# A change to a kernel

A Trainium2 kernel in Tile. Each change is traced through the code before it is run; then its result is given, and at the end why.

## The inputs

From the reference program:

~~~python
D_MODEL = 1024
BATCH = 1
SEQ = 512
DEPTH = 2
CHUNK = 64
Q_BLOCK = 128
N_MIXERS = 2
ATTN_HEADS = 8
ATTN_HEAD_DIM = 64
ATTN_WIDTH = ATTN_HEADS * 2 * ATTN_HEAD_DIM
ROPE_DIM = ATTN_HEAD_DIM // 4
ROPE_THETA = 500000.0
CONV_WIDTH = 3
CONV_CH = D_MODEL
D_FF = -(-8 * D_MODEL // (3 * 256)) * 256
ALPHA = (2 * DEPTH) ** 0.25
BETA = (8 * DEPTH) ** -0.25
N_ATTN_LAYERS = (DEPTH + 1) // 2
N_CONV_LAYERS = DEPTH // 2
LN_EPS = 1e-5
NEG_INF = -1e30
DEPTH_2 = 1
N_HEADS_ATTN = 8
N_KV_HEADS = 2
HEAD_DIM_ATTN = 64
ATTN_GROUP = N_HEADS_ATTN // N_KV_HEADS
WINDOW = 128
ATTN_BLOCK = WINDOW
N_REL_BUCKETS = 32
REL_MAX_DISTANCE = 128
N_HEADS_MLSTM = 4
HEAD_DIM_MLSTM = 128
MLSTM_CHUNK = 64
CONV_WIDTH_2 = 5
ATTN_Q_W = N_HEADS_ATTN * HEAD_DIM_ATTN
ATTN_KV_W = N_KV_HEADS * HEAD_DIM_ATTN
MLSTM_W = N_HEADS_MLSTM * HEAD_DIM_MLSTM
MLSTM_GATE_W = 2 * 2 * N_HEADS_MLSTM
MERGE_W = 2 * D_MODEL
D_IN_PROJ = sum(IN_SPLITS)
N_GROUPS = 4
EXPERTS_PER_GROUP = 8
TOP_K_EXPERT = 2
def setup_inputs(seed=0):
    out = dict(first_inputs(seed))
    for name, value in second_inputs(seed + 1).items():
        if name != "x":
            out[name + "_2"] = value
    return out
def setup_inputs(seed=0):
    import zlib
    import numpy as np
    out = dict(_drawn_inputs(seed))
    spreads = {}
    factors = {'attn_lambda_q2': 5.712,
     'attn_subln_g': 2.909,
     'norm1_g_2': 3.376,
     'attn_q_gain_2': 6.664,
     'attn_k_gain_2': 7.375,
     'attn_sink_2': 8.0,
     'mlstm_conv_b_2': 18.733,
     'mlstm_out_gain_2': 4.933,
     'merge_b_2': 7.072,
     'norm2_g_2': 2.704,
     'b_router_group_2': 3.343,
     'b_router_expert_2': 3.149}
    for name, (base, spread) in spreads.items():
        noise = np.random.default_rng([zlib.crc32(name.encode()), seed]).standard_normal(out[name].shape)
        drawn = base * np.exp(spread * noise) if base else spread * noise
        out[name] = __import__('jax').numpy.asarray(drawn.astype(out[name].dtype))
    for name, factor in factors.items():
        out[name] = (out[name] * factor).astype(out[name].dtype)
    return out
~~~

## The kernel

This version passes the check below. Parts that the changes do not touch are left out, as marked.

~~~python
import math
from contextlib import ExitStack
from itertools import chain, islice
import concourse.bass as bass
import concourse.tile as tile
from concourse import mybir
from concourse._compat import with_exitstack
F32 = mybir.dt.float32
F32R = mybir.dt.float32r
BF16 = mybir.dt.bfloat16
I32 = mybir.dt.int32
U32 = mybir.dt.uint32
# ... lines 13 to 18 left out
P = 128
T = 512
NT = T // P
D = 1024
KD = D // P
# ... lines 24 to 28 left out
NEG = -1e30
# ... lines 30 to 33 left out
def blocks_kernel(ctx: ExitStack, tc: tile.TileContext, a, out):
# ... lines 35 to 45 left out
    ring = dense.enter_context(tc.tile_pool(name="ring", bufs=2))
    def pbank(tag, name="pb"):
        return psum.tile([P, T], F32, tag=tag, name=name)
    def split(hi, lo, src):
        act.activation(hi, src, AF.Copy)
        dve.tensor_tensor(out=lo, in0=src, in1=hi.bitcast(F32), op=ALU.subtract)
    class Weights:
        def __init__(self):
            self.plan, self.raw, self.parts, self.n = [], {}, {}, 0
        def add(self, src, kt, cols, gain=None):
            self.plan.append((src, kt, cols, gain))
        def load(self, i):
            if i < len(self.plan) and i not in self.raw:
                src, kt, cols, gain = self.plan[i]
                raw = ring.tile([P, kt, cols], F32, tag="raw", name="raw")
                if callable(src):
                    src(raw)
                else:
                    for k0, k1 in ((0, kt // 2), (kt // 2, kt)) if i == 0 else ((0, kt),):
                        nc.sync.dma_start(raw[:, k0:k1], src[k0 * P:k1 * P].rearrange("(k p) c -> p k c", p=P))
                if gain is not None:
                    nc.gpsimd.tensor_tensor(out=raw, in0=raw, in1=gain().unsqueeze(2).to_broadcast([P, kt, cols]),
                                            op=ALU.mult)
                self.raw[i] = raw
        def prepare(self, i):
            if i < len(self.plan) and i not in self.parts:
                self.load(i)
                src, kt, cols, _ = self.plan[i]
                hi = ring.tile([P, kt, cols], F32R, tag="whi", name="whi")
                lo = ring.tile([P, kt, cols], F32R, tag="wlo", name="wlo")
                hk = (kt + 1) // 2
                for k0, k1 in ((0, hk), (hk, kt))[:kt]:
                    split(hi[:, k0:k1], lo[:, k0:k1], self.raw[i][:, k0:k1])
                self.parts[i] = (hi, lo)
        def get(self):
            i = self.n
            self.n += 1
            self.prepare(i)
            self.load(i + 1)
            self.prepare(i + 1)
            self.load(i + 2)
            return self.parts.pop(i)
    W = Weights()
    def weave(*streams):
        live = [[0, n, g] for g, n in streams]
        while live:
            e = min(live, key=lambda e: e[0] / e[1])
            e[0] += 1
            if next(e[2], live) is live:
                live.remove(e)
    def run(gen):
        for _ in gen:
            pass
    def mm3(ps, ah, al, bh, bl, start, stop):
        pe.matmul(ps, al, bh, start=start, stop=False)
        pe.matmul(ps, ah, bl, start=False, stop=False)
        pe.matmul(ps, ah, bh, start=False, stop=stop)
    def rsqrt(dst, src, n, eps, scale=1.0):
        h = small.tile([P, n], F32, tag="rs_v", name="rs_v")
        dve.tensor_scalar(out=h, in0=src, scalar1=0.5 * scale, scalar2=0.5 * eps, op0=ALU.mult, op1=ALU.add)
        newton(dst, h, n)
    def newton(dst, h, n):
# ... lines 108 to 112 left out
        for _ in range(3):
# ... lines 114 to 129 left out
    def to_T_half(xt, src, t, g):
        ps = psum.tile([P, 4, P], F32, tag="m", name="tp")
        for j in range(4):
            pe.transpose(ps[:, j, :], src[:, j * P:(j + 1) * P], ident)
        split(xt[0][:, 4 * g:4 * g + 4, t * P:(t + 1) * P],
              xt[1][:, 4 * g:4 * g + 4, t * P:(t + 1) * P], ps)
    def to_T(xt, src, t):
        for g in range(2):
            to_T_half(xt, src[:, g * 512:(g + 1) * 512], t, g)
    VEC = {}
    vecs = const.tile([P, P], F32, tag="vecs", name="vecs")
    def load_vectors(pool):
# ... lines 142 to 154 left out
        act.activation(vecs, vps, AF.Copy)
# ... lines 156 to 160 left out
    def make_bias(pool):
# ... lines 162 to 166 left out
        ps = pbank("m", "bps")
        pe.matmul(ps[0:8], tab, oh, start=True, stop=True)
        sb = pool.tile([8, T], F32, tag="pr1", name="sb")
        act.activation(sb, ps[0:8], AF.Copy)
        nc.gpsimd.dma_start(bias_dram, sb)
    class Norm:
# ... lines 173 to 183 left out
        def tile(self, t):
            x, s = X[:, t, :], self.sums[:, t]
            nm = small.tile([P, 2], F32, tag="lnm", name="lnm")
            for i, c in enumerate((HALF_MEAN, 1.0)):
                dve.tensor_scalar(out=nm[:, i:i + 1], in0=s[:, 0:1], scalar1=s[:, 1:2], scalar2=-c / D,
                                  op0=ALU.add, op1=ALU.mult)
            ss = small.tile([P, 2], F32, tag="nss", name="nss")
            for hh in range(2):
                act.activation(self.scr, x[:, hh * 512:(hh + 1) * 512], AF.Square, scale=HALF_MEAN,
                               bias=nm[:, 0:1], accum_out=ss[:, hh:hh + 1])
            dve.scalar_tensor_tensor(out=x, in0=x, scalar=nm[:, 1:2], in1=self.g, op0=ALU.add, op1=ALU.mult)
            rs = rms_scale(ss, LN_EPS)
            dve.scalar_tensor_tensor(out=x, in0=x, scalar=rs, in1=self.b, op0=ALU.mult, op1=ALU.add)
    HALF_MEAN = (0.5 / D) ** 0.5
    def rms_half(t, hh, ss, scr):
        act.activation(scr, X[:, t, hh * 512:(hh + 1) * 512], AF.Square, scale=HALF_MEAN,
# ... lines 200 to 210 left out
    def plan_out(w, nk, first=None):
        for half, pp in enumerate(out_parts(nk)):
            for k0, kt in (first if half == 0 and first else pp):
                W.add(w[k0 * P:(k0 + kt) * P, half * 512:(half + 1) * 512], kt, 512)
    def out_half0(kh, kl, nk, fin, first=None):
        banks = [None] * NT
        seen = 0
        for k0, kt in first or out_parts(nk)[0]:
            wh, wl = W.get()
            for t in range(NT):
                if banks[t] is None:
                    banks[t] = pbank("g", "po")
                for k in range(kt):
                    mm3(banks[t], kh[:, k0 + k, t * P:(t + 1) * P], kl[:, k0 + k, t * P:(t + 1) * P],
                        wh[:, k, :], wl[:, k, :], seen + k == 0, seen + k == nk - 1)
                if seen + kt == nk:
                    fin(t, 0, banks[t])
                yield
            seen += kt
    def out_half1(kh, kl, nk, fin, done):
        pp = out_parts(nk)[1]
        banks = [None] * NT
        seen = 0
        for k0, kt in pp[:-2]:
            wh, wl = W.get()
            for t in range(NT):
                if banks[t] is None:
                    banks[t] = pbank("g", "po")
                for k in range(kt):
                    mm3(banks[t], kh[:, k0 + k, t * P:(t + 1) * P], kl[:, k0 + k, t * P:(t + 1) * P],
                        wh[:, k, :], wl[:, k, :], seen + k == 0, False)
                yield
            seen += kt
        ws = [(k0, kt) + W.get() for k0, kt in pp[-2:]]
        for t in range(NT):
            if banks[t] is None:
                banks[t] = pbank("g", "po")
            s = seen
            for k0, kt, wh, wl in ws:
                for k in range(kt):
                    mm3(banks[t], kh[:, k0 + k, t * P:(t + 1) * P], kl[:, k0 + k, t * P:(t + 1) * P],
                        wh[:, k, :], wl[:, k, :], s == 0, s == nk - 1)
                    s += 1
# ... lines 254 to 259 stand in the diff
            for evac, (wh, wl) in zip(evacs, ws):
                ps = psum.tile([P, 256], F32, tag="g", name="pq")
                for k in range(KD):
                    mm3(ps, xt[0][:, k, t * P:(t + 1) * P], xt[1][:, k, t * P:(t + 1) * P],
                        wh[:, k, :], wl[:, k, :], k == 0, k == KD - 1)
                evac(t, ps)
                yield
# ... lines 267 to 284 stand in the diff
        load_xt(t)
    with tc.tile_pool(name="att", bufs=2, side="right", reuse_waits="tile") as ap_, \
            tc.tile_pool(name="att1", bufs=1, side="right", reuse_waits="tile") as a1:
        V = a1.tile([P, NT, D], F32, tag="V", name="V")
        oT = (a1.tile([P, KD, T], F32R, tag="oh", name="oh"), a1.tile([P, KD, T], F32R, tag="ol", name="ol"))
        plan_out(a["attn_w_o"][0], KD, WO_FIRST)
        def rotary(x):
            v = x.rearrange("p t (c e) -> p t c e", e=64)
            x1, x2 = v[:, :, :, 0:8], v[:, :, :, 8:16]
            cc = rope[:, 0].unsqueeze(2).to_broadcast([P, NT, 4, 8])
            ss = rope[:, 1].unsqueeze(2).to_broadcast([P, NT, 4, 8])
            tmp = ap_.tile([P, 4, NT * 4, 8], F32, tag="pr1", name="rt")
            tmp = [tmp[:, i].rearrange("p (t c) e -> p t c e", c=4) for i in range(4)]
            for o, i0, i1 in ((0, x1, cc), (1, x2, ss), (2, x2, cc), (3, x1, ss)):
                dve.tensor_tensor(out=tmp[o], in0=i0, in1=i1, op=ALU.mult)
# ... lines 300 to 313 stand in the diff
                pe.transpose(ps[:, t * P:(t + 1) * P], qk[n, h // 2][:, t, h % 2 * P:(h % 2 + 1) * P], ident)
            return ps
        def head_start(h):
            kT = ap_.tile([P, 2, T], F32R, tag="kT", name="kT")
            qT = ap_.tile([P, 2, 2, T], F32R, tag="qT", name="qT")
            up, down = slice(0, 64), slice(64, P)
            ps = head_turned("k", h)
            for c, rows in enumerate((up, down)):
                split(kT[up, c], kT[down, c], ps[rows])
            ps = head_turned("q", h)
            for c, rows in enumerate((up, down)):
                split(qT[up, c, 0], qT[down, c, 0], ps[rows])
                split(qT[down, c, 1], qT[up, c, 1], ps[rows])
            return dict(kT=kT, qT=qT, o=ap_.tile([P, NT, P], F32, tag="o", name="o"),
                        ss=ap_.tile([P, NT], F32, tag="ss", name="ss"))
        def head_scores(u):
            t, qT, kT = u["t"], u["qT"], u["kT"]
            nk = (t + 1) * P
            mx = small.tile([P, 2], F32, tag="mx", name="mx")
            sm = small.tile([P, 2], F32, tag="sm", name="sm")
            S = []
            for c in range(2):
                s = pbank("m", "sc")
                for i in (1, 0):
                    pe.matmul(s[:, :nk], qT[:, c, i, t * P:(t + 1) * P], kT[:, c, :nk], start=i == 1, stop=i == 0)
                dve.memset(s[0:64, nk - 64:nk], NEG)
                dve.reduce_max(out=mx[:, c:c + 1], in_=s[:, :nk], axis=AX.X)
                S.append(s)
            dve.tensor_scalar(out=mx, in0=mx, scalar1=-0.125, scalar2=None, op0=ALU.mult)
            pr = [ap_.tile([P, T], F32, tag=f"pr{c}", name="pr") for c in range(2)]
            for c in range(2):
                act.activation(pr[c][:, :nk], S[c][:, :nk], AF.Exp, bias=mx[:, c:c + 1], scale=0.125,
# ... lines 346 to 354 left out
        def head_turn(u):
            pr, t = u["pr"], u["t"]
            nk = (t + 1) * P
            pt = pbank("m", "pta")
            for b in range(t + 1):
                pe.transpose(pt[:, b * P:(b + 1) * P], pr[:, b * P:(b + 1) * P], ident)
            u["aT"] = ap_.tile([P, T], F32, tag="aT", name="aT", bufs=1)
            act.activation(u["aT"][:, :nk], pt[:, :nk], AF.Copy)
        def head_values(u):
            h, t, rc, o, ss, aT = (u[n] for n in ("h", "t", "rc", "o", "ss", "aT"))
            po = pbank("m", "pov")
            for b in range(t + 1):
                pe.matmul(po[:, :P], aT[:, b * P:(b + 1) * P], V[:, b, h * P:(h + 1) * P],
                          start=b == 0, stop=b == t)
            act.activation(o[:, t, :], po[:, :P], AF.Copy, scale=rc[:, 0:1])
            act.activation(po[:, P:2 * P], po[:, :P], AF.Square, scale=rc[:, 0:1], accum_out=ss[:, t:t + 1])
# ... lines 371 to 377 left out
        def head_out(u, t0, t1):
            h, o, sl = u["h"], u["o"], slice(t0 * P, t1 * P)
            pt = pbank("m", "pto")
            for t in range(t0, t1):
                pe.transpose(pt[:, t * P:(t + 1) * P], o[:, t, :], ident)
            act.activation(oT[0][:, h, sl], pt[:, sl], AF.Copy, scale=gsub)
            dve.scalar_tensor_tensor(out=oT[1][:, h, sl], in0=pt[:, sl], scalar=gsub,
                                     in1=oT[0][:, h, sl].bitcast(F32), op0=ALU.mult, op1=ALU.subtract)
        def attend():
# ... lines 387 to 390 left out
            for i in range(n + 2):
                if i < n:
# ... lines 393 to 398 left out
                    yield
                if i > 1:
# ... lines 401 to 403 left out
                    yield
                if 0 < i <= n:
                    head_turn(units[i - 1])
                    yield
                if i - 3 in ends:
                    head_out(units[i - 3], *ends[i - 3])
            yield
            head_out(units[n - 1], *ends[n - 1])
        norm0 = Norm(a["ln1_g"][0], a["ln1_b"][0])
        gsub = a1.tile([P, 1], F32, tag="gsub", name="gsub")
        nc.sync.dma_start(gsub, a["attn_subln_g"].rearrange("a b -> b a"))
        rope = a1.tile([P, 2, NT, 8], F32, tag="rope", name="rope")
        nc.sync.dma_start(rope, a["c_rope"].rearrange("(t p) c e -> p c t e", p=P))
        lv = ap_.tile([P, 6, 64], F32, tag="pr1", name="lv")
        for i, n in enumerate(("q1", "k1", "q2", "k2")):
            nc.sync.dma_start(lv[:, i, :], bcast_rows(a["attn_lambda_" + n], 64))
        first_v = proj_v(0)
        for t in range(NT):
            split(xt[0][:, :, t * P:(t + 1) * P], xt[1][:, :, t * P:(t + 1) * P],
                  X[:, t, :].rearrange("p (k e) -> p k e", e=P))
            load_x(t)
            next(first_v)
        run(first_v)
        act.mul(gsub, gsub, 1.0 - LAM_INIT)
        lp = lv[:, 4:6]
        dve.tensor_tensor(out=lp, in0=lv[:, 0:4:2, :], in1=lv[:, 1:4:2, :], op=ALU.mult)
        lam2 = a1.tile([P, 2], F32, tag="lam2", name="lam2")
        dve.reduce_sum(out=lam2, in_=lp, axis=AX.X)
        act.activation(lam2, lam2, AF.Exp)
        nlam = a1.tile([P, 1], F32, tag="nlam", name="nlam")
        dve.tensor_tensor(out=nlam, in0=lam2[:, 1:2], in1=lam2[:, 0:1], op=ALU.subtract)
        dve.tensor_scalar(out=nlam, in0=nlam, scalar1=LAM_INIT, scalar2=None, op0=ALU.subtract)
        with tc.manual_schedule(engines={ET.PE}):
            run(proj_qk(0))
# ... lines 438 to 444 stand in the diff
        run(att)
        run(fill)
        xt = new_xt()
        def done0(t, xt=xt):
            norm0.tile(t)
            to_T(xt, X[:, t, :], t)
        run(out_half1(oT[0], oT[1], KD, norm0.residual, done0))
    def plan_cols(w, c0, n=256, gain=None):
        W.add(w[:, c0:c0 + n], KD, n, gain)
    def proj_T(xt, evac, nk=KD):
        wh, wl = W.get()
        for f in range(2):
            ps = pbank("g", "pT")
            for k in range(nk):
                mm3(ps, wh[:, k, f * P:(f + 1) * P], wl[:, k, f * P:(f + 1) * P],
                    xt[0][:, k], xt[1][:, k], k == 0, k == nk - 1)
            evac(f, ps)
            yield
    def proj_T_first(xt, *evacs):
        ws = [W.get() for _ in evacs]
        ps = [[pbank("g", "pT") for _ in range(2)] for _ in evacs]
        for h0, h1 in ((0, 256), (256, 512)):
            for c, (wh, wl) in enumerate(ws):
                for f in range(2):
                    for k in range(KD):
                        mm3(ps[c][f][:, h0:h1], wh[:, k, f * P:(f + 1) * P], wl[:, k, f * P:(f + 1) * P],
                            xt[0][:, k, h0:h1], xt[1][:, k, h0:h1], k == 0, k == KD - 1)
                    if h1 == 512:
# ... lines 473 to 478 left out
    def swiglu(l, xt, norm, done, prep=None):
        with tc.tile_pool(name="ffn", bufs=1, side="right", reuse_waits="tile") as fp, \
                tc.tile_pool(name="ffw", bufs=2, side="right", reuse_waits="tile") as fw:
            hh = fp.tile([P, KF, T], F32R, tag="hh", name="hh")
            hl = fp.tile([P, KF, T], F32R, tag="hl", name="hl")
            for c in range(KF // 2):
                sg = [fw.tile([P, T], F32, tag=f"sg{f}", name="sg", bufs=1) for f in range(2)]
                def gate(f, ps):
                    act.activation(sg[f], ps, AF.Silu)
# ... lines 488 to 490 left out
                if c == 0:
                    proj_T_first(xt, gate, up)
                else:
                    run(proj_T(xt, gate))
                    run(proj_T(xt, up))
            if prep is not None:
# ... lines 497 to 502 left out
    def done1(t, xt=xn):
        norm1.tile(t)
        to_T(xt, X[:, t, :], t)
# ... lines 506 to 509 left out
    swiglu(0, xt, norm1, done1)
    xt = xn
    with tc.tile_pool(name="cnv", bufs=1, side="right", reuse_waits="tile") as cp, \
            tc.tile_pool(name="cnw", bufs=2, side="right", reuse_waits="tile") as cw:
# ... lines 514 to 517 left out
        for c in range(4):
            cg = [cw.tile([P, T], F32, tag=f"cg{f}", name="cg") for f in range(2)]
            yy = [cw.tile([P, T], F32, tag=f"yy{f}", name="yy") for f in range(2)]
            def cgate(f, ps):
                act.activation(cg[f], ps, AF.Copy)
# ... lines 523 to 533 left out
            if c == 0:
                proj_T_first(xt, cgate, conv)
            else:
                run(proj_T(xt, cgate))
                run(proj_T(xt, conv))
            run(proj_T(xt, bgate))
        plan_ffn(1)
        norm2 = Norm(a["ln1_g"][1], a["ln1_b"][1])
        xt = new_xt()
        def done2(t, xt=xt):
            norm2.tile(t)
            to_T(xt, X[:, t, :], t)
        run(out_half0(yT[0], yT[1], KD, norm2.residual))
        run(out_half1(yT[0], yT[1], KD, norm2.residual, done2))
    norm3 = Norm(a["ln2_g"][1], a["ln2_b"][1])
    h1 = new_xt()
    nw = {}
    def prep3(pool):
        nw["pool"] = pool
    def done3(t, xt=h1):
        norm3.tile(t)
        pool = nw["pool"]
        scr = pool.tile([P, 512], F32, tag="sg0", name="scr", bufs=1)
        ss = small.tile([P, 2], F32, tag="nss", name="nss")
        for hh in range(2):
            rms_half(t, hh, ss, scr)
        rs = rms_scale(ss, RMS_EPS)
        for hh in range(2):
            y = pool.tile([P, 512], F32, tag=f"sg{hh}", name="h1", bufs=1)
            cs = slice(hh * 512, (hh + 1) * 512)
            act.activation(y, X[:, t, cs], AF.Copy, scale=rs)
            to_T_half(xt, y, t, hh)
    GATE_ROWS = ((0, 0), (32, 8), (64, 4), (96, 12))
    def gate_weights(dst):
        raw = ml.tile([P, KD, 16], F32, tag="gmr", name="gmr")
        nc.gpsimd.dma_start(raw, a["w_in_2"][0][:, 2816:2832].rearrange("(k p) c -> p k c", p=P))
        nc.gpsimd.memset(dst, 0.0)
        for col, src in GATE_ROWS:
            dve.tensor_copy(dst[:, :, col:col + 4], raw[:, :, src:src + 4])
    def plan_block2():
# ... lines 574 to 588 stand in the diff
                W.add(wb[:, 256 * c:256 * c + 256], 4, 256)
        plan_out(a["w_out_2"][0], KD)
    def norm1_gain():
        c = VEC["norm1_g_2"]
        return vecs[:, c:c + KD]
    plan_block2()
    swiglu(1, xt, norm3, done3, prep3)
    lnx.close()
    left = ctx.enter_context(ExitStack())
    ml = left.enter_context(tc.tile_pool(name="ml", bufs=1, side="right", reuse_waits="tile"))
    mid = ctx.enter_context(ExitStack())
    yp = mid.enter_context(tc.tile_pool(name="yp", bufs=1, reuse_waits="tile"))
    mq = ml.tile([P, 4, T], F32, tag="mq", name="mq")
    mk = ml.tile([P, 4, T], F32, tag="mk", name="mk")
    va_ = ml.tile([P, NT, 4, P + 1], F32, tag="mv", name="mv")
    nc.gpsimd.memset(va_[:, :, :, P:P + 1], 1.0)
    grow = ml.tile([P, T], F32, tag="grow", name="grow")
    om = ml.tile([P, NT, 512], F32, tag="om", name="om")
    yT = (yp.tile([P, 4, T], F32R, tag="yh", name="yh"), yp.tile([P, 4, T], F32R, tag="yl", name="yl"))
    wp = ctx.enter_context(ExitStack())
    w1 = wp.enter_context(tc.tile_pool(name="w1", bufs=1, side="right", reuse_waits="tile"))
    w2 = wp.enter_context(tc.tile_pool(name="w2", bufs=2, side="right", reuse_waits="tile"))
    wgain = w1.tile([P, 2], F32, tag="wgain", name="wgain")
    for i, key in enumerate(("attn_q_gain_2", "attn_k_gain_2")):
        nc.gpsimd.dma_start(wgain[:, i:i + 1], bass.AP(tensor=a[key].tensor, offset=a[key].offset,
                                                       ap=[[0, 2], [1, 64], [1, 1]]))
    dve.tensor_scalar(out=wgain[:, 0:1], in0=wgain[:, 0:1], scalar1=0.125, scalar2=None, op0=ALU.mult)
    sink = w1.tile([P, 8], F32, tag="sink", name="sink")
    nc.gpsimd.dma_start(sink, bcast_rows(a["attn_sink_2"], 8))
    bias = w1.tile([P, 8, 384], F32, tag="bias", name="bias")
    nc.gpsimd.dma_start(bias, bass.AP(tensor=bias_dram.tensor, offset=bias_dram.offset,
                                      ap=[[1, P], [T, 8], [1, 384]]))
    kT = w1.tile([P, 2, 2, T], F32R, tag="kT", name="kT")
    qa = w1.tile([P, NT, 512], F32, tag="qa", name="qa")
    kv = w1.tile([P, NT, 256], F32, tag="kv", name="kv")
    def head_norm(x, n):
        v = x.rearrange("p t (h e) -> p t h e", e=64)
        ss = w1.tile([P, NT, n], F32, tag="hss", name="hss")
        for t in range(NT):
            sq = w2.tile([P, n, 64], F32, tag="sb", name="sq")
            dve.tensor_tensor(out=sq, in0=v[:, t], in1=v[:, t], op=ALU.mult)
            dve.reduce_sum(out=ss[:, t], in_=sq, axis=AX.X)
        ssf = ss.rearrange("p t h -> p (t h)")
        rs = w1.tile([P, NT, n], F32, tag="hrs", name="hrs")
        rsqrt(rs.rearrange("p t h -> p (t h)"), ssf, NT * n, RMS_EPS, 1.0 / 64)
        for t in range(NT):
# ... lines 635 to 642 stand in the diff
        nc.gpsimd.memset(cw_[i][:, 0:2], 0.0)
        nc.gpsimd.memset(cw_[i][:, T + 2:T + 4], 0.0)
    hb = yp.tile([P, 24], F32, tag="hb", name="hb")
    dve.tensor_scalar(out=hb, in0=vecs[:, VEC["mlstm_conv_b_2"]:VEC["mlstm_conv_b_2"] + 24], scalar1=0.5,
                      scalar2=None, op0=ALU.mult)
    def proj_qk_m():
        for c in range(4):
            def conv5(f, ps):
                ch = 2 * c + f
                x = cw_[f]
                act.activation(x[:, 2:T + 2], ps, AF.Copy)
                y = w2.tile([P, T], F32, tag="cy", name="cy", bufs=1)
                dve.tensor_scalar(out=y, in0=x[:, 0:T], scalar1=vec("mlstm_conv_w_2", ch),
                                  scalar2=vec("mlstm_conv_b_2", ch), op0=ALU.mult, op1=ALU.add)
                for i in range(1, 5):
                    dve.scalar_tensor_tensor(out=y, in0=x[:, i:T + i], scalar=vec("mlstm_conv_w_2", 8 * i + ch),
                                             in1=y, op0=ALU.mult, op1=ALU.add)
                dst = (mq if ch < 4 else mk)[:, ch % 4, :]
                act.activation(dst, y, AF.Tanh, scale=0.5)
# ... lines 662 to 670 stand in the diff
        b = a["mlstm_gate_b_2"]
        for col, src in GATE_ROWS:
            nc.gpsimd.dma_start(gb_[col:col + 4], bass.AP(tensor=b.tensor, offset=b.offset + src,
                                                          ap=[[1, 4], [1, 1]]))
        gh, gl = W.get()
        ps = pbank("g", "pgm")
        for k in range(KD):
            mm3(ps, gh[:, k], gl[:, k], h1[0][:, k, :], h1[1][:, k, :], k == 0, k == KD - 1)
        act.activation(grow, ps, AF.Identity, bias=gb_)
        yield
    def window_attn():
        up, down = slice(0, 64), slice(64, P)
        def turn(x):
            ps = pbank("m", "wt")
            for t in range(NT):
                pe.transpose(ps[:, t * P:(t + 1) * P], x[:, t], ident)
            return ps
        def parts(dst, rows_hi, rows_lo, ps, rows, i):
            gain = wgain[rows, i:i + 1]
            act.activation(dst[rows_hi], ps[rows], AF.Copy, scale=gain)
            dve.scalar_tensor_tensor(out=dst[rows_lo], in0=ps[rows], scalar=gain, in1=dst[rows_hi].bitcast(F32),
                                     op0=ALU.mult, op1=ALU.subtract)
        ps = turn(kv[:, :, 0:P])
        for g, rows in enumerate((up, down)):
            parts(kT[:, g, 0], up, down, ps, rows, 1)
            parts(kT[:, g, 1], down, up, ps, rows, 1)
        yield
        def queries(i):
            ps = turn(qa[:, :, i * P:(i + 1) * P])
            qT = w2.tile([P, 2, T], F32R, tag="qT", name="qT")
            for j, rows in enumerate((up, down)):
# ... lines 702 to 704 left out
        yield
        units = [dict(t=t, g=i // 2, i=i) for i in range(4) for t in range(NT)]
        for n in range(len(units) + 1):
            if n < len(units):
# ... lines 709 to 713 left out
                yield
            if n > 0:
                yield from window_values(units[n - 1])
    def window_scores(u):
# ... lines 718 to 722 left out
        for j in range(2):
            s = pbank("m", "ws")
# ... lines 725 to 727 left out
            dve.tensor_tensor_reduce(out=sb[:, j, :nk], in0=s[:, :nk], in1=bias[:, h0 + j, 384 - off - nk:384 - off][:, ::-1],
                                     scale=1.0, scalar=NEG, op0=ALU.add, op1=ALU.max,
# ... lines 730 to 742 left out
    def window_values(u):
# ... lines 744 to 746 left out
        for j in range(2):
            pt = pbank("m", "wpt")
# ... lines 749 to 751 left out
            act.activation(p_[:, :nb * P], pt[:, :nb * P], AF.Copy)
            pT.append(p_)
        yield
        po = psum.tile([P, 2, 64], F32, tag="m", name="wpo")
        for j in range(2):
            for b in range(nb):
                pe.matmul(po[:, j, :], pT[j][:, b * P:(b + 1) * P], kv[:, lo + b, P + 64 * g:P + 64 * g + 64],
                          start=b == 0, stop=b == nb - 1)
        dve.tensor_tensor(out=ya[:, t, 64 * h0:64 * h0 + 128].rearrange("p (h e) -> p h e", e=64),
                          in0=po,
                          in1=u["rd"].unsqueeze(2).to_broadcast([P, 2, 64]), op=ALU.mult)
        yield
    def branch_T(y, scales=None):
        for i in range(4):
            ps = pbank("m", "btp")
            for t in range(NT):
                pe.transpose(ps[:, t * P:(t + 1) * P], y[:, t, i * P:(i + 1) * P], ident)
            if scales is None:
                split(yT[0][:, i, :], yT[1][:, i, :], ps)
            else:
                act.activation(yT[0][:, i, :], ps, AF.Copy, scale=scales(i))
                dve.scalar_tensor_tensor(out=yT[1][:, i, :], in0=ps, scalar=scales(i),
                                         in1=yT[0][:, i, :].bitcast(F32), op0=ALU.mult, op1=ALU.subtract)
            yield
    run(proj_attn())
    head_norm(qa, 8)
    head_norm(kv[:, :, 0:P], 2)
    ya = qa
    def gemms():
        yield from proj_qk_m()
        yield from proj_v_m()
# ... lines 783 to 795 stand in the diff
    m1 = mp.enter_context(tc.tile_pool(name="m1", bufs=1, side="right", reuse_waits="tile"))
    neg_dram = dram.tile([8, T], F32, name="neg_dram")
    acol = m1.tile([P, 10, 64], F32, tag="acol", name="acol")
    floor = m1.tile([P, NT, 64], F32, tag="floor", name="floor")
    tri = m1.tile([P, 2, P], F32, tag="tri", name="tri")
    nc.gpsimd.dma_start(tri, a["c_tri"].rearrange("c s t -> s c t"))
    PAIRS = [(0, 1), (1, 2), (2, 3), (0, 2), (1, 3), (0, 3)]
    FW, BW = slice(0, 4), slice(32, 36)
    def tl(t):
        return slice(t * P, (t + 1) * P)
    def gate_rows():
        gp = ExitStack()
        g1 = gp.enter_context(tc.tile_pool(name="g1", bufs=1, side="right", reuse_waits="tile"))
        z = grow[64:128]
        e = g1.tile([P, T], F32, tag="e", name="e")
        l = g1.tile([P, T], F32, tag="l", name="l")
        dve.scalar_tensor_tensor(out=e[64:128], in0=z, scalar=-1.0, in1=z, op0=ALU.mult, op1=ALU.max)
        act.activation(e[64:128], e[64:128], AF.Exp, scale=-1.0)
        act.activation(e[64:128], e[64:128], AF.Ln, bias=1.0)
        dve.scalar_tensor_tensor(out=l[64:128], in0=z, scalar=0.0, in1=e[64:128], op0=ALU.min, op1=ALU.subtract)
        lf = g1.tile([64, T], F32, tag="lf", name="lf")
        act.activation(lf, l[64:128], AF.Copy)
        L = g1.tile([64, T], F32, tag="L", name="L")
        M = g1.tile([64, T], F32, tag="M", name="M")
        one = g1.tile([64, P], F32, tag="one", name="one")
        zero = g1.tile([64, P], F32, tag="zero", name="zero")
        R = g1.tile([64, 6, P], F32, tag="R", name="R")
        for x, c in ((L, 0.0), (M, 0.0), (one, 1.0), (zero, 0.0), (R, 0.0)):
            nc.gpsimd.memset(x, c)
        yield
# ... lines 826 to 849 left out
        yield
# ... lines 851 to 858 left out
        for n, (lo, hi) in enumerate(PAIRS):
# ... lines 860 to 862 left out
        yield
        ps = psum.tile([P, 2, NT, 64], F32, tag="m", name="gps")
# ... lines 865 to 867 left out
        act.activation(acol[:, 0:4, :], ps[:, 0], AF.Copy)
        act.activation(floor, ps[:, 1], AF.Exp, scale=-1.0)
        ps = psum.tile([P, 6, 64], F32, tag="m", name="gps2")
        for n in range(6):
            pe.transpose(ps[:, n, :], R[:, n, :], ident[:64, :64])
        act.activation(acol[:, 4:10, :], ps, AF.Copy)
        gp.close()
        yield
    def mlstm_head(h):
# ... lines 877 to 888 left out
        yield
        prev = None
        for i in range(NT + 1):
            if i < NT:
# ... lines 893 to 914 left out
                yield
            if prev is not None:
                n, Qp = prev
                ov = psum.tile([P, 2, 256], F32, tag="m", name="ov")
                for j in range(n + 1):
                    pe.matmul(ov[:, 0, 0:P + 1], Qp[:, j, :], va_[:, j, h, :], start=j == 0, stop=j == n)
                for j in range(n, NT):
                    pe.matmul(ov[:, 1, 0:P + 1], Qp[:, j + 1, :], va_[:, j, h, :], start=j == n, stop=j == NT - 1)
# ... lines 923 to 927 left out
                act.activation(hh[:, n, :], ov[:, 0, 0:P], AF.Copy, scale=den[:, 0:1])
# ... lines 929 to 932 left out
                yield
# ... lines 934 to 936 left out
        for t in range(NT):
            o = om[:, t, h * P:(h + 1) * P]
            dve.scalar_tensor_tensor(out=o, in0=hh[:, t, :], scalar=rs[:, t:t + 1], in1=o,
                                     op0=ALU.mult, op1=ALU.mult)
        yield
# ... lines 942 to 946 left out
    def merge(i, out_cb):
        for c in range(4):
            def gate(f, ps):
                k = VEC["merge_b_2"] - VEC["mlstm_conv_b_2"] + 8 * i + 2 * c + f
                act.activation(tg[f], ps, AF.Tanh, scale=0.5, bias=hb[:, k:k + 1])
            yield from proj_T(h1, gate)
            yield from proj_T(yT, lambda f, ps: out_cb(2 * c + f, tg[f], ps), nk=4)
    def merge_a(d, g, ps):
        dve.scalar_tensor_tensor(out=ua[:, d, :], in0=g, scalar=1.0, in1=ps, op0=ALU.add, op1=ALU.mult)
    def mlstm():
        for h in range(4):
            yield from mlstm_head(h)
    weave((merge(0, merge_a), 16), (mlstm(), 40))
    run(branch_T(om, lambda i: vec("mlstm_out_gain_2", i)))
# ... lines 961 to 978 left out
    EXPERT_W = (("w_expert_gate_2", 4, DX), ("w_expert_up_2", 4, DX), ("w_expert_down_2", 2, D))
    pieces = {}
    NP2 = 4
    RING = [("pcs", "piece")] * 6 + [("ring", t) for t in ("raw", "raw", "whi", "whi", "wlo", "wlo")] \
        + [("pcs2", "piece")] * NP2
    pools = {"pcs": pcs, "ring": ring}
    PIECES = ((0, 0), (1, 0), (0, 1), (1, 1), (2, 0), (2, 1))
    def piece_tile(n, place):
        pool, tag = RING[place % len(RING)]
        _, rows, cols = EXPERT_W[PIECES[n % 6][0]]
        return pools[pool].tile([P, rows, cols], F32, tag=tag, name="piece", bufs=RING.count((pool, tag)))
    def piece_rows(w, rows, hh):
        return w[hh * rows * P:(hh + 1) * rows * P].rearrange("(p k) c -> p k c", p=P)
    def load_pieces(end):
        for n in range(sum(len(got) for got in pieces.values()), min(end, 6 * E_)):
            e, (i, hh) = n // 6, PIECES[n % 6]
            key, rows, _ = EXPERT_W[i]
# ... lines 996 to 1044 left out
    ss2 = [small.tile([P, 2], F32, tag="nss4", name="nss", bufs=4) for _ in range(NT)]
    xT = {}
    def turn_half(t, hh):
        xT[t, hh] = r2.tile([P, 4, P], F32, tag="xT", name="xT", bufs=3)
        ps = psum.tile([P, 4, P], F32, tag="m", name="rtp")
        for j in range(4):
            pe.transpose(ps[:, j, :], X[:, t, (4 * hh + j) * P:(4 * hh + j + 1) * P], ident)
        act.activation(xT[t, hh], ps, AF.Copy)
    def route(t):
# ... lines 1054 to 1075 left out
        for hh in range(2):
            cs = slice(hh * 512, (hh + 1) * 512)
            hf = r2.tile([P, 512], F32, tag="hf", name="hf", bufs=1)
            dve.scalar_tensor_tensor(out=hf, in0=X[:, t, cs], scalar=rs, in1=n2g[:, cs], op0=ALU.mult, op1=ALU.mult)
            split(*(h[:, t, cs].rearrange("p (k n) -> p n k", n=P) for h in (h2h, h2l)),
# ... lines 1081 to 1083 left out
    def one_hot(g, ts=slice(0, NT)):
# ... lines 1085 to 1094 left out
    def place(t):
# ... lines 1096 to 1099 left out
        one_hot(0, slice(t, t + 1))
        if t == 0:
            first.extend(psum.tile([P, 2, GRP * SLOTS], F32, tag="g", name="fst") for _ in range(4))
        oh = groups[0][0]
        for d in range(KD):
            for part, h in enumerate((h2l, h2h)):
                pe.matmul(first[d // 2][:, d % 2], h[:, t, d * P:(d + 1) * P], oh[:, t],
                          start=t + part + d % 2 == 0, stop=t == NT - 1 and part == 1 and d % 2 == 1)
# ... lines 1108 to 1112 left out
    wo2 = [W.get() for _ in range(2)]
    for t in range(NT):
        ps = pbank("m", "po")
        for i, (wh, wl) in enumerate(wo2):
            for k in range(4):
                kk = 4 * i + k
                mm3(ps, uT[0][:, kk, t * P:(t + 1) * P], uT[1][:, kk, t * P:(t + 1) * P],
                    wh[:, k, :], wl[:, k, :], kk == 0, kk == KD - 1)
# ... lines 1121 to 1138 left out
    for i, ps in enumerate(first):
        act.activation(groups[0][1][:, 2 * i:2 * i + 2, :], ps, AF.Copy)
# ... lines 1141 to 1165 left out
    for i, s_ in enumerate((s1, s2)):
# ... lines 1167 to 1172 left out
    act.activation(tw3[:, :, :, 0], tok.unsqueeze(2).to_broadcast([P, NT, E_]), AF.Copy)
    act.activation(tw[:, :, 3 * E_:], tok.unsqueeze(2), AF.Copy)
# ... lines 1175 to 1181 left out
    def gather(oh, xg, n, d0, d1):
        per = T // n
        for d in range(d0, d1, per):
            ps = psum.tile([P, per, n], F32, tag="m", name="gat")
            for i in range(per):
                cs = slice((d + i) * P, (d + i + 1) * P)
                for t in range(NT):
                    for part, h in enumerate((h2l, h2h)):
                        pe.matmul(ps[:, i, :], h[:, t, cs], oh[:, t], start=t == 0 and part == 0,
                                  stop=t == NT - 1 and part == 1)
            act.activation(xg[:, d:d + per, :], ps, AF.Copy)
    LOW, HIGH = slice(0, 64), slice(64, 128)
    def slot_rows(n, oh, wt, idx, w):
        ps = psum.tile([SLOTS, n, 4], F32, tag="m", name="sr")
# ... lines 1196 to 1200 left out
        act.activation(w, ps[:, :, 1], AF.Copy)
# ... lines 1202 to 1204 left out
    def group_rows(g):
# ... lines 1206 to 1210 left out
        up, low = slice(HALF, SLOTS), slice(0, HALF)
# ... lines 1212 to 1214 left out
    def quarter(i):
        return slice(i * HALF, (i + 1) * HALF)
# ... lines 1217 to 1224 left out
    def gate_up_few(gu, xs, pc_):
        zero = ident[0:HALF].bitcast(BF16)[:, 2 * HALF:].unsqueeze(1)
        pe.matmul(gu, zero[:, :, 0:P], zero[:, :, 0:P].to_broadcast([HALF, 4, P]), start=True, stop=False)
        for k in range(KD):
            st = dict(start=False, stop=k == KD - 1)
            for q in range(4):
                cs = slice(q % 2 * 256, q % 2 * 256 + 256)
                pe.matmul(gu[quarter(q), cs], xs(k)[:, 0:HALF],
                          pc_[(2 if q < 2 else 0) + k // 4][:, k % 4, cs], **st)
    def gate_up(e, xs):
        gu = pbank("g", "gu")
# ... lines 1236 to 1240 left out
    def activated(gu, w, s, st):
        act.activation(s, gu[HIGH], AF.Silu)
        for hh in range(2):
            cs = slice(hh * 256, hh * 256 + 256)
            dve.scalar_tensor_tensor(out=st[:, cs].rearrange("s (k n) -> s n k", k=2),
                                     in0=s[:, cs].rearrange("s (n k) -> s n k", k=2), scalar=w,
                                     in1=gu[LOW, cs].rearrange("s (n k) -> s n k", k=2), op0=ALU.mult, op1=ALU.mult)
        return st
    def turned(s, hT):
        ps = psum.tile([P, 4, SLOTS], F32, tag="m", name="htp")
        for f in range(4):
            pe.transpose(ps[:, f, :], s[:, f * P:(f + 1) * P], ident[LOW, LOW])
        act.activation(hT, ps, AF.Copy)
        return hT
    def down_all(y, hT, pc_):
        for f in range(4):
            st = dict(start=f == 0, stop=f == 3)
            for c, rows in enumerate((LOW, HIGH)):
# ... lines 1259 to 1266 left out
    def down(e, hT):
        y = pbank("g", "y")
# ... lines 1269 to 1273 left out
    def send(y, idx, e=None):
        yt = scr[LOW, next(turn) % 2, :]
        for c, rows in enumerate((LOW, HIGH)):
            act.activation(yt[:, c * 512:(c + 1) * 512], y[rows], AF.Copy)
        if e is not None:
            for c in range(2):
                part = yt[quarter(0), c * 512:(c + 1) * 512]
                dve.scalar_tensor_tensor(out=part, in0=y[quarter(2 * c + 1)], scalar=few[quarter(0), e:e + 1],
                                         in1=part, op0=ALU.mult, op1=ALU.add)
# ... lines 1283 to 1291 left out
    def late_hidden(oh, wt, pc_):
        xr = scr[LOW, 2, :]
        for c in range(2):
            ps = pbank("m", "lg")
            for t in range(NT):
                for part, h in enumerate((h2l, h2h)):
                    pe.matmul(ps[LOW], oh[:, t], h[:, t, c * 512:(c + 1) * 512],
                              start=t == 0 and part == 0, stop=t == NT - 1 and part == 1)
            act.activation(xr[:, c * 512:(c + 1) * 512], ps[LOW], AF.Copy)
        slot_rows(1, lambda t, r: oh[:, t], wt, late_i, late_w)
        xg = scr[:, 3, 0:T].rearrange("p (k n) -> p k n", n=SLOTS)
        ps = psum.tile([P, KD, SLOTS], F32, tag="m", name="ltp")
        for k in range(KD):
            pe.transpose(ps[:, k, :], xr[:, k * P:(k + 1) * P], ident[:64, :64])
        act.activation(xg, ps, AF.Copy)
        gu = pbank("g", "gu")
        gate_up_all(gu, lambda k: xg[:, k, :], pc_)
        return activated(gu, late_w, scr[LOW, 2, T:], scr[LOW, 2, 0:T])
    def late_out(s, pc_):
        y = pbank("g", "y")
# ... lines 1312 to 1317 left out
    def remaining_blocks():
        n = nc.values_load(cnt2[0:1, E_:E_ + 1], min_val=0, max_val=T // SLOTS - 2)
        with tc.If(n > 0):
            with tc.For_i(0, E_ // G_, 1) as e0, tc.For_i(0, G_, 1) as e1:
# ... lines 1322 to 1325 left out
                with tc.For_i(0, m, 1):
                    pc_ = {}
                    for n in range(6):
                        i, hh = PIECES[n]
                        key, rows, _ = EXPERT_W[i]
# ... lines 1331 to 1406 left out
def kernel(**inputs):
    import numpy as np
    import concourse.bacc as bacc
    from concourse.bass_utils import run_bass_kernel_spmd
# ... lines 1411 to 1419 left out
~~~

## The check

Each version is built for the chip and then run in the instruction-level simulator with its race detector on. The run must end, and the outputs must be finite and agree with the reference within bounds. A version can fail by a data race, a semaphore race, a deadlock, NaN or inf, wrong values, a read of memory that it has not written, or a refusal by the build. The simulator fills memory that was never written with NaN and refuses most reads of bytes that still belong to an earlier tile. Tile gives a tile its slot at its first write; tiles of one tag take their slots in the order in which the code first writes them, while other ready work may be reordered; a deadlock over slots is found when the kernel is built. The race detector takes semaphore waits and drains, with what follows from them, as order. Queue order serves between TensorE's matmuls and transposes, except in the row-tile case below; on another engine it does not order a compute instruction's write after an earlier compute instruction's read, whatever the distance. It also counts as data races, when nothing orders them, two engines on one PSUM bank and 32-partition quadrant, reads included; two matmuls from different row tiles of one tiling mode into one bank and quadrant; and two Pool instructions in which different Q7 cores both read or both write the same 16 partitions, the cores being counted from each operand's start partition. A wait on an engine's compute instruction covers its earlier compute instructions. Most reads of SBUF or PSUM bytes last written under another tensor's name are refused, padding included.

## Change 1, to the kernel above

~~~diff
--- before.py
+++ after.py
@@ -254,6 +254,32 @@
             fin(t, 1, banks[t])
             done(t)
             yield
+    def plan_wide(w, gain=None):
+        for k0 in (0, 4):
+            W.add(w[k0 * P:(k0 + 4) * P], 4, 512, gain and (lambda k0=k0: gain()[:, k0:k0 + 4]))
+    def proj_wide(xt, evac, whole=False):
+        banks = [None] * NT
+        def part(t, j, w):
+            if banks[t] is None:
+                banks[t] = pbank("g", "pq")
+            for k in range(4):
+                kk = 4 * j + k
+                mm3(banks[t], xt[0][:, kk, t * P:(t + 1) * P], xt[1][:, kk, t * P:(t + 1) * P],
+                    w[0][:, k, :], w[1][:, k, :], kk == 0, kk == KD - 1)
+            if j == 1:
+                evac(t, banks[t])
+        if whole:
+            ws = [W.get() for _ in range(2)]
+            for t in range(NT):
+                for j in range(2):
+                    part(t, j, ws[j])
+                    yield
+        else:
+            for j in range(2):
+                w = W.get()
+                for t in range(NT):
+                    part(t, j, w)
+                    yield
     def proj_tm(xt, *evacs):
         ws = [W.get() for _ in evacs]
         for t in range(NT):
@@ -267,18 +293,22 @@
     xt = new_xt()
     wq = a["attn_w_qkv"][0]
     def plan_v(c):
-        W.add(wq[:, 2048 + 256 * c:2304 + 256 * c], KD, 256)
+        plan_wide(wq[:, 2048 + 512 * c:2560 + 512 * c])
     def plan_qk(c):
-        W.add(wq[:, 256 * c:256 * c + 256], KD, 256)
-        W.add(wq[:, 1024 + 256 * c:1280 + 256 * c], KD, 256)
-    ATT_WEAVE = ((12, 21), (12, 24), (10, 21), (2, 9), (4, 9), (4, 12), (7, 2))
+        for k0 in (0, 4):
+            def load(raw, k0=k0):
+                for i in range(2):
+                    nc.sync.dma_start(raw[:, :, 256 * i:256 * i + 256],
+                                      wq[k0 * P:(k0 + 4) * P, 1024 * i + 256 * c:1024 * i + 256 * c + 256]
+                                      .rearrange("(k p) c -> p k c", p=P))
+            W.add(load, 4, 512)
+    ATT_WEAVE = ((8, 14), (8, 24), (8, 13), (8, 12), (4, 15), (4, 12), (7, 7))
     WO_FIRST = [(0, 4), (4, 2), (6, 1), (7, 1)]
     plan_v(0)
     for c in range(4):
+        if c == 3:
+            plan_v(1)
         plan_qk(c)
-        if c in (1, 2):
-            plan_v(c)
-    plan_v(3)
     load_xt(0)
     W.load(0)
     for t in range(1, NT):
@@ -300,14 +330,18 @@
             dve.tensor_tensor(out=x1, in0=tmp[0], in1=tmp[1], op=ALU.subtract)
             dve.tensor_tensor(out=x2, in0=tmp[2], in1=tmp[3], op=ALU.add)
         def proj_v(c):
-            yield from proj_tm(xt, lambda t, ps: act.activation(V[:, t, 256 * c:256 * c + 256], ps, AF.Copy))
+            yield from proj_wide(xt, lambda t, ps: act.activation(V[:, t, 512 * c:512 * c + 512], ps, AF.Copy))
         qk = {}
         def proj_qk(pair):
-            for n in "qk":
-                x = ap_.tile([P, NT, 256], F32, tag=n, name=n, bufs=2 if n == "q" else 1)
-                yield from proj_tm(xt, lambda t, ps: act.activation(x[:, t, :], ps, AF.Copy))
-                rotary(x)
-                qk[n, pair] = x
+            x = {n: ap_.tile([P, NT, 256], F32, tag=n, name=n, bufs=2 if n == "q" else 1) for n in "qk"}
+            def evac(t, ps):
+                for i, n in enumerate("qk"):
+                    act.activation(x[n][:, t, :], ps[:, 256 * i:256 * i + 256], AF.Copy)
+                if t == NT - 1:
+                    for n in "qk":
+                        rotary(x[n])
+                        qk[n, pair] = x[n]
+            yield from proj_wide(xt, evac)
         def head_turned(n, h):
             ps = pbank("m", "pt" + n)
             for t in range(NT):
@@ -438,7 +472,7 @@
             load_vectors(ap_)
             make_bias(ap_)
         wo = out_half0(oT[0], oT[1], KD, norm0.residual, WO_FIRST)
-        fill = chain(proj_qk(1), proj_v(1), proj_qk(2), proj_v(2), proj_qk(3), proj_v(3), wo)
+        fill = chain(proj_qk(1), proj_qk(2), proj_v(1), proj_qk(3), wo)
         att = attend()
         for parts, steps in ATT_WEAVE:
             weave((islice(fill, parts), parts), (islice(att, steps), steps))
@@ -574,15 +608,13 @@
         w = a["w_in_2"][0]
         def cols(c0):
             plan_cols(w, c0, gain=norm1_gain)
-        for c in range(3):
-            cols(256 * c)
+        plan_wide(w[:, 0:512], norm1_gain)
+        cols(512)
         for c in range(4):
             cols(768 + 256 * c)
-        for c in range(2):
-            cols(1792 + 256 * c)
+        plan_wide(w[:, 1792:2304], norm1_gain)
         W.add(gate_weights, KD, P, norm1_gain)
-        for c in range(2):
-            cols(2304 + 256 * c)
+        plan_wide(w[:, 2304:2816], norm1_gain)
         for i, wb in enumerate((a["w_branch_attn_2"][0], a["w_branch_mlstm_2"][0])):
             for c in range(4):
                 cols(2832 + 1024 * i + 256 * c)
@@ -635,8 +667,7 @@
             dve.tensor_tensor(out=v[:, t], in0=v[:, t], in1=rs[:, t].unsqueeze(2).to_broadcast([P, n, 64]),
                               op=ALU.mult)
     def proj_attn():
-        yield from proj_tm(h1, *[lambda t, ps, c=c: act.activation(qa[:, t, 256 * c:256 * c + 256], ps, AF.Copy)
-                                 for c in range(2)])
+        yield from proj_wide(h1, lambda t, ps: act.activation(qa[:, t, :], ps, AF.Copy), whole=True)
         yield from proj_tm(h1, lambda t, ps: act.activation(kv[:, t, :], ps, AF.Copy))
     cw_ = [w2.tile([P, T + 4], F32, tag=f"cin{i}", name="cin", bufs=1) for i in range(2)]
     for i in range(2):
@@ -662,9 +693,8 @@
                 dve.scalar_tensor_tensor(out=dst, in0=dst, scalar=1.0, in1=y, op0=ALU.add, op1=ALU.mult)
             yield from proj_T(h1, conv5)
     def proj_v_m():
-        for c in range(2):
-            yield from proj_tm(h1, lambda t, ps: act.activation(
-                va_[:, t, 2 * c:2 * c + 2, 0:P], ps.rearrange("p (h e) -> p h e", e=P), AF.Copy))
+        yield from proj_wide(h1, lambda t, ps: act.activation(
+            va_[:, t, :, 0:P], ps.rearrange("p (h e) -> p h e", e=P), AF.Copy))
     def proj_gates():
         gb_ = small.tile([P, 1], F32, tag="gmb", name="gmb", bufs=1)
         nc.gpsimd.memset(gb_, 0.0)
@@ -783,13 +813,10 @@
         yield from proj_gates()
     weave((gemms(), 17), (window_attn(), 50))
     def proj_o():
-        for c in range(2):
-            cs = slice(256 * c, 256 * c + 256)
-            def gate(t, ps):
-                act.activation(om[:, t, cs], ps, AF.Tanh, scale=0.5)
-                dve.tensor_scalar(out=om[:, t, cs], in0=om[:, t, cs], scalar1=0.5, scalar2=0.5,
-                                  op0=ALU.mult, op1=ALU.add)
-            yield from proj_tm(h1, gate)
+        def gate(t, ps):
+            act.activation(om[:, t], ps, AF.Tanh, scale=0.5)
+            dve.tensor_scalar(out=om[:, t], in0=om[:, t], scalar1=0.5, scalar2=0.5, op0=ALU.mult, op1=ALU.add)
+        yield from proj_wide(h1, gate)
     weave((proj_o(), 8), (branch_T(ya), 4))
     wp.close()
     mp = ctx.enter_context(ExitStack())
~~~

### Trace

1. Hunks in order.
 - `plan_wide`/`proj_wide`: new. Two ring entries of [P,4,512] each; four tag "g" banks held per call; 8 yields.
 - `plan_v`, `plan_qk`: columns regrouped. `ATT_WEAVE` and the plan order change.
 - `proj_v`, `proj_qk`: V slices 512 wide; tiles q and k are filled from one bank, with both rotaries at t=3.
 - `fill`: chain reordered.
 - `plan_block2`: wide entries for columns 0:512, 1792:2304 and 2304:2816.
 - `proj_attn`, `proj_v_m`, `proj_o`: wide versions writing qa, va_ and om.

2. Ring space. A wide raw, whi or wlo tile is 4*512 = 2048 floats per partition, and the old one was 8*256 = 2048. Slot sizes do not change.

3. Does plan order match consumption? Plan: v0, qk0, qk1, qk2, v1, qk3, then wo. Use: `proj_v(0)`, `proj_qk(0)`, then `chain(proj_qk(1), proj_qk(2), proj_v(1), proj_qk(3), wo)`. They match. In block 2: 0:512 (two gets in qa), 512:768 (kv), four conv entries, 1792:2304 (`proj_v_m`), gates, 2304:2816 (`proj_o`). These match too.

4. The `load` closure binds `k0` by default, and `c` is the parameter of `plan_qk`. Two DMAs fill raw[:, :, 0:256] and 256:512, so the tile is fully written. The gain lambda gives [P,4], broadcast to [P,4,512], which fits.

5. PSUM. Each `banks[t]` is [P,512] F32, one bank. `start` is set only at kk=0 and `stop` at kk=7, so each bank carries one group. `out_half0` also holds four "g" banks at once, and the weave partners printed here (attend, window_attn, branch_T) use "m". With `whole=True`, the second `get` prepares a third whi that waits for entry i. Entry i's matmuls at t=0..3 use four banks and need no evacuation, so the slot comes free.

6. First trips of `first_v`: each `next` runs part(t, 0) after the split of column block t. The j=1 parts follow in `run(first_v)`, so every operand is written first.

7. Attend steps. Printed yields: i=0 gives 1, i=1 gives 2, i=2..31 give 3 each, i=32 gives 2, i=33 gives 1, and one more follows the loop. With 8 heads * 4 tiles = 32 units that is 97. `if i - 3 in ends: head_out(...)` stands after the last yield of iteration i, so it runs on the following `next`. Unit u is written out no earlier than iteration u+3: unit 27 on the 91st next, 28 on the 94th, 29 on the 96th, 30 on the 97th, and 31 only on the 98th, after the final yield.

8. Could tile k (bufs 1), together with tag "pr1", lock up? Taking head h to start at i=4h (those lines are left out), its start is next 12h-2. k(1) is first written at fill 5 of (8,14), after 7 steps; head 1's turn of k(0) is on next 10, and the rotary at fill 8 comes after 13 steps. For k(2) the rotary comes after 14+21=35, and head 3 starts on 34. For k(3) it comes after 51+11=62, and head 5 starts on 58. Each rotary follows the release it needs, so no slot cycle arises on that order.

9. V(1) finishes by step 51, and head 4's first values (unit 16, i=18) run on next 53. The write comes first.

10. Now wo. After the four groups of 8 parts, 14+24+13+12 = 63 attend steps are used. Group (4,15) runs wo entry (0,4); (4,12) runs entry (4,2), starting after 78 steps; (7,7) runs entry (6,1) for t=0..3 and (7,1) for t=0..2, starting after 90 steps. Are the oT blocks written before the matmuls that read them?

11. Run (7,7) by hand. `min` takes the first stream on a tie, so the order is fill 1, next 91, fill 2, next 92, fill 3, next 93, fill 4, next 94, fill 5, next 95, fill 6, next 96, fill 7, next 97. Fill 5 is head 7 t=0 after 94 nexts, fill 6 is t=1 after 95, and fill 7 is t=2 after 96. `islice(att, 7)` stops without the 98th next, so the last `head_out` waits for `run(att)`.

12. The order of units and the `ends` table are in lines left out. Does any order save it? By fill 7 the wo parts have read every (head, t) block except head 7 t=3: 31 of 32. Within 96 nexts only units 0..29 can have been put out, at most 30 blocks. At least one block is therefore read before its write, whatever the order. With heads in order, head 7 t=1 is read before unit 29's output; if `ends` gives whole heads, head 5 t=0 is already early after 78 steps.

13. Comparison with the old numbers: (7,2) began after 96 steps. Its second attend call was next 97, and its retry was blocked by no limit until two had been taken. Those two were next 97 and next 98, the latter running the final `head_out` and ending the generator after fill 4. So entry (7,1) followed every write. The new 7 steps, totalling 97, lose exactly that call.

14. Effect: oT is a bufs=1 tile, and the early matmul reads columns of "oh" and "ol" that nothing has written. Tile orders the later write after this read, so it is no data race; the read finds fill or an earlier tile's bytes.

15. Remaining places. `va_[:, t, :, 0:P]` against ps "p (h e)" is [P,4,128], which fits. `om[:, t]` and `qa[:, t, :]` are [P,512]. PSUM is read by ScalarE only. These close.

16. Weighing: the ring, the banks and the q/k order hold. The weave counts put output-projection matmuls ahead of the `head_out` that writes their operand, by a count independent of unit order. The forecast is a read of unwritten oT, with NaN as its possible later face.

Verdict before the run: it reads memory that it has not written, or goes out of bounds (chance of passing: 10 in 100).

### Result

The version read memory that it had not written, or went out of bounds.

~~~text
RuntimeError: Attempt to read data for sbuf tensor ol_97 (id: 14) accessed memory that's uninitialized
~~~

## Trying a fix

Steps 10 to 14 found this fault. `ol_97` is the tile named "ol", `oT[1]`, which `mm3` reads first. `ATT_WEAVE` starts entries (4,2) and (6,1) after 78 and 90 steps, and group (7,7) withholds next 98. A repair must restore starts 84 and 96 and the final call.

~~~diff
--- before.py
+++ after.py
@@ -303,5 +303,5 @@
                                       .rearrange("(k p) c -> p k c", p=P))
             W.add(load, 4, 512)
-    ATT_WEAVE = ((8, 14), (8, 24), (8, 13), (8, 12), (4, 15), (4, 12), (7, 7))
+    ATT_WEAVE = ((8, 14), (8, 24), (8, 13), (8, 12), (4, 21), (4, 12), (7, 2))
     WO_FIRST = [(0, 4), (4, 2), (6, 1), (7, 1)]
     plan_v(0)
~~~

With heads in order, heads 0 to 3 are put out by next 55, before entry (0,4) starts at 63. Head 5 is out by 79, before 84, and head 6 by 91, before 96. Next 98 runs before entry (7,1). The first four groups keep their q, k and V order. The remaining risks are left-out `ends` lines and an ordering or value fault elsewhere in the wide projections that the read concealed. Chance of passing: 85 in 100.

The patched version passed the check.

The run confirms that the patched version, not run on a chip, passes. It cures the fault: writes precede their reads. The wide projections stay; the group of entry (0,4) takes six more `attend` steps and the last group five fewer, so the total rises from 97 to 98. "must restore starts 84 and 96" is too strong: by the forecast's own order, which guesses at left-out lines, heads 5 and 6 are out by 79 and 91. In that order starts of 79 and 91 would do, where the failing counts gave 78 and 90, and next 98 must come before the parts of entry (7,1) that read what it writes. No other starts were tried.

## Why change 1 failed

The rule comes from the check's statement: a version can fail by a read of memory that it has not written. Tile takes its dependencies from the order in which the code issues reads and writes, and `ATT_WEAVE` sets that order for `head_out` and `wo`. Before the change the counts gave 84 and 96 calls ahead of the last two groups and 98 in all, which kept each write first.

A chip would be harmed too (not run): the code issues the matmul on bytes never written, giving a wrong projection.

The trace in hindsight. The forecast was right. Steps 11 and 12 decided it, and their counts hold: fill 7 after 96 calls, 31 blocks read, at most 30 written. Step 7's 97 yields rest on printed yields with lines left out between them; the passing sums of 98 support it.

Step 13's "Its second attend call was next 97" is false: the first was next 97 and the second next 98, as its next sentence says. Its "lose exactly that call" fits the totals, 97 against 98, but is too narrow as the cause: fills 5 to 7 run after 94 to 96 calls instead of 98. One more call after fill 7 would not have helped.

Step 8's head starts and step 12's head order rest on left-out lines, so which block was read early first stays open. The result settles step 14's "fill or an earlier tile's bytes": uninitialised. Step 16 named no second fault, and the patched version showed none.

To carry over. When a change retunes the counts that interleave a producing generator with a consuming one, recount for each consumer part how many producer calls precede it, including a final write after the last yield.
